# A change to a kernel

A Trainium2 kernel in raw Bass. Each change is traced through the code before it is run; then its result is given, and at the end why.

## The inputs

From the reference program:

~~~python
D_MODEL = 1024
BATCH = 1
SEQ = 256
DEPTH = 2
DEC_BATCH = 8
DEC_SEQ = 4
PAST_LEN = 1024
PAGE_SIZE = 128
N_A_LAYERS = DEPTH // 2
N_B_LAYERS = DEPTH - N_A_LAYERS
EPS = 1e-6
NEG = -1e30
CHUNK = 128
D_AV = 2 * D_MODEL
A_GROUPS = 8
A_GROUP_DIM = D_AV // A_GROUPS
HEAD_DIM = 64
WINDOWS = (128, 512, 2048)
DILATIONS = (1, 4, 16)
N_GROUPS_B = len(WINDOWS)
HPG = 4
N_HEADS_B = N_GROUPS_B * HPG
ATT_W = N_HEADS_B * HEAD_DIM
PEER_HEADS = 8
N_KEYS = 128
N_EXPERTS = N_KEYS * N_KEYS
D_QUERY = 256
D_HALF = D_QUERY // 2
PEER_TOPK = 16
PEER_BLOCK = 256
kernel_name = "yoco_gmlp_dilated_peer_step"
_drawn_inputs = setup_inputs
def setup_inputs(seed: int = 0) -> dict:
    key = jax.random.key(seed)
    ks = jax.random.split(key, 24)
    f32 = jnp.float32
    def nrm(k, shape, scale):
        return jax.random.normal(k, shape, f32) * scale
    def gain(k, shape):
        return 1.0 + 0.05 * jax.random.normal(k, shape, f32)
    lens = [min(w, PAST_LEN) for w in WINDOWS]
    return {
        'x_prompt': nrm(ks[0], (BATCH, SEQ, D_MODEL), 1.0),
        'x_sample': nrm(ks[1], (DEC_BATCH, DEC_SEQ, D_MODEL), 1.0),
        'cache_kv_w128': nrm(ks[2], (DEC_BATCH, lens[0], 2, HPG, HEAD_DIM), 1.0),
        'cache_kv_w512': nrm(ks[3], (DEC_BATCH, lens[1], 2, HPG, HEAD_DIM), 1.0),
        'cache_kv_w2048': nrm(ks[4], (DEC_BATCH, lens[2], 2, HPG, HEAD_DIM), 1.0),
        'a_norm': gain(ks[5], (N_A_LAYERS, D_MODEL)),
        'a_w_in': nrm(ks[6], (N_A_LAYERS, D_MODEL, 2 * D_AV), D_MODEL ** -0.5),
        'a_v_norm': gain(ks[7], (N_A_LAYERS, D_AV)),
        'a_w_s': nrm(ks[8], (N_A_LAYERS, A_GROUPS, CHUNK, CHUNK), 0.5 * CHUNK ** -0.5),
        'a_b_s': 1.0 + 0.1 * jax.random.normal(ks[9], (N_A_LAYERS, A_GROUPS, CHUNK), f32),
        'a_w_out': nrm(ks[10], (N_A_LAYERS, D_AV, D_MODEL), D_AV ** -0.5),
        'kv_norm': gain(ks[11], (D_MODEL,)),
        'w_kv': nrm(ks[12], (D_MODEL, 2 * ATT_W), D_MODEL ** -0.5),
        'b_norm': gain(ks[13], (N_B_LAYERS, D_MODEL)),
        'b_w_q': nrm(ks[14], (N_B_LAYERS, D_MODEL, ATT_W), D_MODEL ** -0.5),
        'b_w_o': nrm(ks[15], (N_B_LAYERS, ATT_W, D_MODEL), ATT_W ** -0.5),
        'ffn_norm': gain(ks[16], (DEPTH, D_MODEL)),
        'peer_w_q': nrm(ks[17], (DEPTH, D_MODEL, PEER_HEADS * D_QUERY), D_MODEL ** -0.5),
        'peer_sub_keys': nrm(ks[18], (DEPTH, 2, N_KEYS, D_HALF), D_HALF ** -0.5),
        'peer_u': nrm(ks[19], (DEPTH, N_EXPERTS, D_MODEL), D_MODEL ** -0.5),
        'peer_v': nrm(ks[20], (DEPTH, N_EXPERTS, D_MODEL), PEER_HEADS ** -0.5),
        'final_norm': gain(ks[21], (D_MODEL,)),
    }
def setup_inputs(seed=0):
    import zlib
    import numpy as np
    out = dict(_drawn_inputs(seed))
    spreads = {}
    factors = {'b_norm': 3.868}
    for name, (base, spread) in spreads.items():
        noise = np.random.default_rng([zlib.crc32(name.encode()), seed]).standard_normal(out[name].shape)
        drawn = base * np.exp(spread * noise) if base else spread * noise
        out[name] = __import__('jax').numpy.asarray(drawn.astype(out[name].dtype))
    for name, factor in factors.items():
        out[name] = (out[name] * factor).astype(out[name].dtype)
    return out
~~~

## The kernel

This version passes the check below. Parts that the changes do not touch are left out, as marked.

~~~python
from contextlib import ExitStack
import numpy as np
import concourse.bass as bass
from concourse import mybir
F32 = mybir.dt.float32
U32 = mybir.dt.uint32
ACT = mybir.ActivationFunctionType
ALU = mybir.AluOpType
AXX = mybir.AxisListType.X
P = 128
D = 1024
DC = D // P
NPROMPT, NB, NS = 256, 8, 4
NSAMP = NB * NS
T = NPROMPT + NSAMP
TILES = [(0, 128), (128, 128), (256, 32)]
EPS = 1e-6
DAV = 2 * D
FC = DAV // P
AG = 8
HP = 16
PH = 8
TOP = 16
NK = 128
NQ = 4
EQ = NK // NQ
GT = 8
NGG = T // GT
NG, HPG, HD = 3, 4, 64
WINDOWS = (128, 512, 2048)
DILS = (1, 4, 16)
NHB = NG * HPG
AW = NHB * HD
AC = AW // P
PAST = 1024
SLOPES = [float(np.float32(2.0 ** (-8.0 * (i + 1) / NHB))) for i in range(NHB)]
CK = [128, 128, 64]
CS = [1, 4, 4]
COFF = [0, 256, 1280]
KV = 2304
SCOLS = sum(CK) + NG * NSAMP
BLK = 2048
R = 4
BIG = -3.0e38
TO_ACT = [("u", FC), ("v", 12), ("q0", HP), ("s0", 12), ("U0", NK),
          ("k", AC), ("vn", 9), ("qb", AC), ("qn", 2), ("sp", 2), ("so", 1), ("pp", 20),
          ("q1", HP), ("s1", 12), ("U1", NK)]
TO_DVE = [("na", 1), ("gate", FC), ("wo", DC), ("n0", 1), ("e0", 3), ("GV0", NQ * (NGG + DC)),
          ("nb", 1), ("qk", 48), ("sc", 3), ("ps", 24), ("ob", DC), ("n1", 1), ("e1", 3),
          ("GV1", NQ * (NGG + DC)), ("nf", 1)]
def starts(stages):
    at, out = 0, {}
    for name, n in stages:
        out[name] = at
        at += n
    return out
def build(nc, i, o):
    A0, D0 = starts(TO_ACT), starts(TO_DVE)
    with ExitStack() as ctx:
        def sb(name, shape, dt=F32):
            return ctx.enter_context(nc.sbuf_tensor(name, shape, dt))
        def sem(name):
            return ctx.enter_context(nc.semaphore(name))
        xT = sb("xT", [P, DC, T])
        hT = sb("hT", [P, DC, T])
        rs = sb("rs", [P, 3, T])
        stat = sb("stat", [P, 16])
        ring = sb("ring", [P, R, BLK])
        wide = sb("wide", [P, 16 * T])
        mid = sb("mid", [P, 3 * DAV])
        big = sb("big", [P, 2 * EQ * T])
        work = sb("work", [P, 5632])
        slots = sb("slots", [P, 3, 3 * P])
        ident = sb("ident", [P, P])
        iota = sb("iota", [P, P])
        ones = sb("ones", [P, P])
        gains = sb("gains", [P, 6, DC])
        skT = sb("skT", [P, 2, 2, NK])
        sbias = sb("sbias", [P, SCOLS])
        ps = ctx.enter_context(nc.psum_tensor("ps", [P, 8, 512], F32))
        def view(t, at, *shape, parts=P):
            n = int(np.prod(shape))
            v = t[0:parts, at:at + n]
            if len(shape) == 1:
                return v
            names = "abcd"[:len(shape)]
            return v.rearrange(f"p ({' '.join(names)}) -> p {' '.join(names)}",
                               **{c: s for c, s in zip(names, shape)})
# ... lines 89 to 99 left out
        S = view(big, EQ * T, HP, NK)
# ... lines 101 to 107 left out
        pos12 = work[:, 1024:1280].bitcast(U32).rearrange("p (a b) -> p a b", a=2)
        posf = view(work, 1280, 2, PH * TOP)
        gs = view(work, 1536, 3 * PH, TOP)
        gsum = view(work, 1920, 3 * PH)
        grec = view(work, 1944, 3 * PH)
        eg = view(work, 1968, 3, 3, P)
        hot1 = view(work, 0, 4 * GT, NK)
        hot2 = view(work, 4 * GT * NK, 4 * GT, EQ)
        C = view(big, 0, 2, EQ, T)
        aq = view(wide, 0, AC, T)
        ak = view(wide, AC * T, AC, T)
        Sk = view(wide, 2 * AC * T, NG, P)
        Ss = view(wide, 2 * AC * T + 384, SCOLS)
        av = view(mid, 0, 3, AW)
# ... lines 122 to 130 left out
        blocks_begun = sem("blocks_begun")
        x_loaded, consts_loaded, mix_loaded = sem("x_loaded"), sem("consts_loaded"), sem("mix_loaded")
        act_full, act_free = sem("act_full"), sem("act_free")
        dve_full, dve_free = sem("dve_full"), sem("dve_free")
        ones_set = sem("ones_set")
        x_ready = sem("x_ready")
        squares = sem("squares")
        ms_ready, root_ready = sem("ms_ready"), sem("root_ready")
        h_ready = sem("h_ready")
        v_square, v_ready, ws_ready, ug_ready = sem("v_square"), sem("v_ready"), sem("ws_ready"), sem("ug_ready")
        exp_in, exp_out = sem("exp_in"), sem("exp_out")
        slot_ready, hot_ready = sem("slot_ready"), sem("hot_ready")
        dstep = sem("dstep")
        vc_loaded, dist_loaded = sem("vc_loaded"), sem("dist_loaded")
        k_landed = [sem("k_landed0"), sem("k_landed1")]
        k_used = sem("k_used")
        sm_in, sm_exp, sm_out = sem("sm_in"), sem("sm_exp"), sem("sm_out")
        pp_in, pp_exp, pp_out = sem("pp_in"), sem("pp_exp"), sem("pp_out")
        moved = sem("moved")
        av_saved, kv_saved, out_done = sem("av_saved"), sem("kv_saved"), sem("out_done")
        block = ctx.enter_context(nc.Block())
        @block.sync
        def _(sp):
            sp.dma_start(xT[:], i["xT"]).then_inc(x_loaded, 16)
            n = 0
            for name in ("w_in_u", "w_in_v", "w_out", "peer_q0", "U0", "V0", "w_k", "w_v", "w_q",
                         "w_o", "peer_q1", "U1", "V1"):
                if name.startswith("V"):
                    continue
                src = i[name]
                if name.startswith("U"):
                    vsrc = i["V" + name[1]]
                    per = 64 // NQ
                    order = [(src, 0)]
                    for q in range(NQ):
                        if q + 1 < NQ:
                            order.append((src, (q + 1) * per))
                        order.append((vsrc, q * per))
                    for s, b0 in order:
                        with sp.Fori(0, per // R) as it:
                            for r in range(R):
                                sp.wait_ge(blocks_begun, it * R + (n + r - R + 2))
                                sp.dma_start(ring[:, r, :], s[it * R + (b0 + r)]).then_inc(landed[r], 16)
                        n += per
                    continue
                for b in range(src.shape[0]):
                    if n >= R:
                        sp.wait_ge(blocks_begun, n - R + 2)
                    sp.dma_start(ring[:, n % R, :], src[b]).then_inc(landed[n % R], 16)
                    n += 1
        @block.gpsimd
        def _(pool):
            pool.memset(ones[:], 1.0)
            pool.memset(S3[:, 2, :], 0.0).then_inc(ones_set, 1)
            for t, s in ((ident[:], "ident"), (iota[:], "iota"), (gains[:], "gains"),
                         (skT[:], "skT"), (sbias[:], "sbias")):
                pool.dma_start(t, i[s]).then_inc(consts_loaded, 16)
            pool.dma_start(vgain, i["vgain"].partition_broadcast(P)).then_inc(mix_loaded, 16)
            pool.dma_start(bsp, i["bsp"].partition_broadcast(P)).then_inc(mix_loaded, 16)
            pool.dma_start(bss, i["bss"].partition_broadcast(P)).then_inc(mix_loaded, 16)
            pool.dma_start(wsp, i["wsp"]).then_inc(mix_loaded, 16)
            pool.dma_start(wss[0:NSAMP], i["wss"]).then_inc(mix_loaded, 16)
            pool.dma_start(maskp, i["maskp"]).then_inc(mix_loaded, 16)
            pool.dma_start(masks[0:NSAMP], i["masks"]).then_inc(mix_loaded, 16)
            pool.wait_ge(v_ready, 1)
            pool.dma_start(o["a_v_prompt"], v[:, 1, :]).then_inc(av_saved, 16)
            pool.dma_start(o["a_v_sample"], v[0:NSAMP, 2, :]).then_inc(av_saved, 16)
            pool.wait_ge(x_ready, 2)
            pool.dma_start(dist, i["dist"]).then_inc(dist_loaded, 16)
            cache = [i["cache0"], i["cache1"], i["cache2"]]
            def load_cache(dst, b, which, done):
                for g in range(NG):
                    n, s = CK[g], CS[g]
                    rows = cache[g][b].rearrange("(r s) k c -> r s k c", r=n)[:, 0:s, which, :]
                    d = dst[0:n, COFF[g]:COFF[g] + s * 256].rearrange("p (s c) -> p s c", s=s)
                    pool.dma_start(d, rows).then_inc(done, 16)
            for b in range(NB):
                if b >= 2:
                    pool.wait_ge(k_used, b - 1)
                load_cache(Kc[:, b % 2, :], b, 0, k_landed[b % 2])
                load_cache(Vc[:, b, :], b, 1, vc_loaded)
            pool.wait_ge(act_free, A0["qn"])
            pool.dma_start(o["kT"], ak).then_inc(kv_saved, 16)
            pool.dma_start(o["v_prompt"], av[:, 0:2, :]).then_inc(kv_saved, 16)
            pool.dma_start(o["v_sample"], av[0:NSAMP, 2, :]).then_inc(kv_saved, 16)
            pool.wait_ge(h_ready, 6)
            pool.dma_start(o["yT"], hT[:]).then_inc(out_done, 16)
            pool.wait_ge(av_saved, 16 * 2)
            pool.wait_ge(kv_saved, 16 * 3)
            pool.wait_ge(out_done, 16)
        @block.tensor
        def _(pe):
            state = {"block": 0}
            def arrived(n, i4=None, rounds=0):
                want = 16 * (n // R + 1)
                pe.wait_ge(landed[n % R], want if i4 is None else i4 * (16 * rounds) + want)
                return n % R
            def act_bank(stage, k):
                if k < 4:
                    if A0[stage] > 0:
                        pe.wait_ge(act_free, A0[stage])
                else:
                    pe.wait_ge(act_free, A0[stage] + k - 3)
                return k % 4
            def dve_bank(stage, k):
                if k < 4:
                    if D0[stage] > 0:
                        pe.wait_ge(dve_free, D0[stage])
                else:
                    pe.wait_ge(dve_free, D0[stage] + k - 3)
                return 4 + k % 4
            def mean_square(stage, nth):
                pe.wait_ge(squares, nth)
                b = dve_bank(stage, 0)
                for c in range(DC):
                    last = pe.matmul(ps[:, b, 0:T], ones[:], hT[:, c, :], start=(c == 0), stop=(c == DC - 1))
                last.then_inc(dve_full, 1)
# ... lines 248 to 286 left out
            for c in range(DC):
                r = arrived(state["block"])
                b = dve_bank("wo", c)
                for f in range(FC):
# ... lines 291 to 294 left out
                    if f == 0:
                        last.then_inc(blocks_begun, 1)
                last.then_inc(dve_full, 1)
                state["block"] += 1
            def peer(layer):
                mean_square(f"n{layer}", 2 + 2 * layer)
                pe.wait_ge(h_ready, 2 + 3 * layer)
                project(f"q{layer}", 8)
                pe.wait_ge(act_free, A0[f"s{layer}"])
                for m, (t0, tn) in enumerate(TILES):
                    for g4 in range(4):
                        b = act_bank(f"s{layer}", 4 * m + g4)
                        for j in range(4):
                            hp = 4 * g4 + j
                            last = pe.matmul(ps[0:tn, b, j * NK:(j + 1) * NK], qT[:, hp, t0:t0 + tn],
                                             skT[:, layer, hp % 2, :], start=True, stop=True)
                        last.then_inc(act_full, 1)
                def slot_transposes():
                    for m in range(3):
                        pe.wait_ge(slot_ready, layer + 1)
                        b = dve_bank(f"e{layer}", m)
                        for a in range(3):
                            last = pe.transpose(ps[:, b, a * P:(a + 1) * P], eg[:, m, a, :], ident[:])
                        last.then_inc(dve_full, 1)
                def up(q):
                    n0 = state["block"]
                    k0 = A0[f"U{layer}"] + q * EQ
                    with pe.Fori(0, EQ // 8) as it:
                        for j in range(8):
                            if j % 2 == 0:
                                r = arrived(n0 + j // 2, it, 1)
                            pe.wait_ge(act_free, it * 8 + (k0 + j - 3))
                            for c in range(DC):
                                at = ((j % 2) * DC + c) * P
                                last = pe.matmul(ps[:, j % 4, 0:T], ring[:, r, at:at + P], hT[:, c, :],
                                                 start=(c == 0), stop=(c == DC - 1))
                                if c == 0 and j % 2 == 0:
                                    last.then_inc(blocks_begun, 1)
                            last.then_inc(act_full, 1)
                    state["block"] += EQ // 2
                def gates(q):
                    k0 = D0[f"GV{layer}"] + q * NGG + max(q - 0, 0) * DC
                    h0 = (layer * NQ + q) * NGG
                    with pe.Fori(0, NGG // 4) as it:
                        for j in range(4):
                            pe.wait_ge(hot_ready, it * 4 + (h0 + j + 1))
                            pe.wait_ge(dve_free, it * 4 + (k0 + j - 3))
                            for t in range(GT):
                                last = pe.matmul(ps[:, 4 + j, t * EQ:(t + 1) * EQ], hot1[:, j * GT + t, :],
                                                 hot2[:, j * GT + t, :], start=True, stop=True)
                            last.then_inc(dve_full, 1)
                def down(q):
                    n0 = state["block"]
                    k0 = D0[f"GV{layer}"] + (q + 1) * NGG + q * DC
                    pe.wait_ge(dve_free, k0)
                    with pe.Fori(0, 2) as it:
                        for dc in range(4):
                            pe.wait_ge(dve_free, it * 4 + (k0 + dc - 3))
                            for hb in range(2):
                                r = arrived(n0 + 2 * dc + hb, it, 2)
                                for e in range(16):
                                    last = pe.matmul(ps[:, 4 + dc, 0:T], ring[:, r, e * P:(e + 1) * P],
                                                     C[:, q % 2, hb * 16 + e, :],
                                                     start=(hb == 0 and e == 0), stop=(hb == 1 and e == 15))
                                    if e == 0:
                                        last.then_inc(blocks_begun, 1)
                            last.then_inc(dve_full, 1)
                    state["block"] += 16
                up(0)
                slot_transposes()
                pe.wait_ge(dve_free, D0[f"GV{layer}"])
                for q in range(NQ):
                    gates(q)
                    if q + 1 < NQ:
                        up(q + 1)
                    down(q)
            peer(0)
            mean_square("nb", 3)
            pe.wait_ge(h_ready, 3)
            project("k", 3)
            for fg in range(3):
                r = arrived(state["block"])
                for m, (t0, tn) in enumerate(TILES):
                    b = act_bank("vn", 3 * fg + m)
                    for c in range(DC):
                        last = pe.matmul(ps[0:tn, b, 0:256], hT[:, c, t0:t0 + tn], ring[:, r, c * 256:(c + 1) * 256],
                                         start=(c == 0), stop=(c == DC - 1))
                        if m == 0 and c == 0:
                            last.then_inc(blocks_begun, 1)
                    last.then_inc(act_full, 1)
                state["block"] += 1
            pe.wait_ge(h_ready, 4)
            project("qb", 3)
            for k in range(2):
                b = act_bank("qn", k)
                for j in range(3):
                    last = pe.transpose(ps[0:NSAMP, b, j * P:(j + 1) * P], aq[:, 3 * k + j, NPROMPT:T], ident[:])
                last.then_inc(act_full, 1)
            pe.wait_ge(act_free, A0["sp"])
            for b_ in range(NB):
                for g in range(NG):
# ... lines 396 to 419 left out
            def prompt_scores(u):
                h, m = u // 2, u % 2
                row = (h % 2) * HD
                for g in range(NG):
                    b = dve_bank("ps", 3 * u + g)
                    pe.matmul(ps[:, b, 0:P * (m + 1)], aq[row:row + HD, 2 * g + h // 2, m * P:(m + 1) * P],
                              ak[row:row + HD, 2 * g + h // 2, 0:P * (m + 1)],
                              start=True, stop=True).then_inc(dve_full, 1)
# ... lines 428 to 497 left out
        def _(act):
            def full(stage, k):
                act.wait_ge(act_full, A0[stage] + k + 1)
                return k % 4
            def norm_part(nth):
                act.wait_ge(x_ready, nth - 1) if nth > 1 else act.wait_ge(x_loaded, 16)
                act.activation(hT[:], xT[:], ACT.Square).then_inc(squares, 1)
                act.wait_ge(ms_ready, nth if nth == 1 else nth + 1)
                act.activation(rs[:, 1, :], rs[:, 0, :], ACT.Sqrt).then_inc(root_ready, 1)
            act.wait_ge(ones_set, 1)
            norm_part(1)
            for c in range(FC):
                b = full("u", c)
                act.activation(uT[:, c, :], ps[:, b, 0:T], ACT.Gelu_apprx_tanh).then_inc(act_free, 1)
            for fg in range(4):
                for m, (t0, tn) in enumerate(TILES):
                    b = full("v", 3 * fg + m)
                    act.activation(v[0:tn, m, fg * 512:(fg + 1) * 512], ps[0:tn, b, :],
                                   ACT.Gelu_apprx_tanh).then_inc(act_free, 1)
            act.wait_ge(act_free, A0["q0"])
            act.wait_ge(moved, 1)
            for m, (t0, tn) in enumerate(TILES):
# ... lines 520 to 524 left out
            def peer(layer):
                norm_part(2 + 2 * layer)
                if layer == 1:
                    act.wait_ge(kv_saved, 16 * 3)
                for c in range(HP):
                    b = full(f"q{layer}", c)
                    act.activation(qT[:, c, :], ps[:, b, 0:T], ACT.Copy).then_inc(act_free, 1)
                def up(q):
                    k0 = A0[f"U{layer}"] + q * EQ
                    with act.Fori(0, EQ // 8) as it:
                        for j in range(8):
                            act.wait_ge(act_full, it * 8 + (k0 + j + 1))
                            act.activation(C[:, q % 2, it * 8 + j, :], ps[:, j % 4, 0:T],
                                           ACT.Gelu_apprx_tanh).then_inc(act_free, 1)
                if layer == 0:
                    act.wait_ge(av_saved, 16 * 2)
                for m, (t0, tn) in enumerate(TILES):
                    for g4 in range(4):
                        b = full(f"s{layer}", 4 * m + g4)
                        act.activation(S3[0:tn, m, g4 * 512:(g4 + 1) * 512], ps[0:tn, b, :], ACT.Copy).then_inc(act_free, 1)
                up(0)
                act.wait_ge(exp_in, layer + 1)
                act.activation(gs, gs, ACT.Exp).then_inc(exp_out, 1)
                for q in range(1, NQ):
                    up(q)
            peer(0)
            norm_part(3)
            for c in range(AC):
                b = full("k", c)
                act.activation(ak[:, c, :], ps[:, b, 0:T], ACT.Copy).then_inc(act_free, 1)
            for fg in range(3):
                for m, (t0, tn) in enumerate(TILES):
                    b = full("vn", 3 * fg + m)
                    act.activation(av[0:tn, m, fg * 256:(fg + 1) * 256], ps[0:tn, b, 0:256],
                                   ACT.Copy).then_inc(act_free, 1)
            for c in range(AC):
                b = full("qb", c)
                act.activation(aq[:, c, :], ps[:, b, 0:T], ACT.Copy, scale=HD ** -0.5).then_inc(act_free, 1)
            for k in range(2):
                b = full("qn", k)
                act.activation(qn[:, k * 384:(k + 1) * 384], ps[0:NSAMP, b, 0:384], ACT.Copy).then_inc(act_free, 1)
            act.wait_ge(sm_in, 1)
            act.activation(Ss, Ss, ACT.Exp, bias=stat[:, 9:10], accum_out=stat[:, 10:11]).then_inc(sm_exp, 1)
# ... lines 568 to 598 left out
        def _(dve):
            count = {"n": 0, "it": None, "per": 0}
            def link(ins):
                count["n"] += 1
                ins.then_inc(dstep, 1)
                it = count["it"]
                dve.wait_ge(dstep, count["n"] if it is None else it * count["per"] + count["n"])
            def loop(n, per, body):
                n0 = count["n"]
                with dve.Fori(0, n) as it:
                    count["it"], count["per"] = it, per
                    body(it)
                assert count["n"] == n0 + per, (count["n"] - n0, per)
                count["it"], count["n"] = None, n0 + n * per
            def full(stage, k):
                dve.wait_ge(dve_full, D0[stage] + k + 1)
                return 4 + k % 4
            def newton(r, ms, tmp):
                link(dve.tensor_tensor(tmp, r, r, ALU.mult))
                link(dve.tensor_tensor(tmp, tmp, ms, ALU.mult))
                link(dve.tensor_scalar(tmp, tmp, -0.5, 1.5, ALU.mult, ALU.add))
                link(dve.tensor_tensor(r, r, tmp, ALU.mult))
            def norm(stage, nth_root, gain):
                b = full(stage, 0)
                dve.tensor_scalar(rs[:, 0, :], ps[:, b, 0:T], 1.0 / D, EPS, ALU.mult, ALU.add).then_inc(dve_free, 1)
                dve.wait_ge(dve_free, D0[stage] + 1)
                dve.engine_nop().then_inc(ms_ready, 1)
                dve.wait_ge(root_ready, nth_root)
                link(dve.reciprocal(rs[:, 2, :], rs[:, 1, :]))
                newton(rs[:, 2, :], rs[:, 0, :], rs[:, 1, :])
                scaled(gain)
            def scaled(gain):
                for c in range(DC):
                    last = dve.scalar_tensor_tensor(out=hT[:, c, :], in0=xT[:, c, :], scalar=gains[:, gain, c:c + 1],
                                                    in1=rs[:, 2, :], op0=ALU.mult, op1=ALU.mult)
                last.then_inc(h_ready, 1)
            def add_chunks(stage):
                for c in range(DC):
                    b = full(stage, c)
                    dve.tensor_tensor(xT[:, c, :], xT[:, c, :], ps[:, b, 0:T], ALU.add).then_inc(dve_free, 1)
                dve.wait_ge(dve_free, D0[stage] + DC)
                dve.engine_nop().then_inc(x_ready, 1)
            dve.memset(stat[:], 1.0).then_inc(moved, 1)
            dve.wait_ge(consts_loaded, 16 * 5)
            dve.wait_ge(x_loaded, 16)
            norm("na", 1, 0)
            dve.wait_ge(mix_loaded, 16 * 7)
            dve.tensor_tensor(wsp, wsp, maskp.unsqueeze(1).broadcast_to((P, AG, P)), ALU.mult)
            dve.tensor_tensor(wss[0:NSAMP], wss[0:NSAMP],
                              masks[0:NSAMP].unsqueeze(1).broadcast_to((NSAMP, AG, NSAMP)), ALU.mult).then_inc(ws_ready, 1)
            dve.wait_ge(v_square, 1)
            dve.tensor_scalar(stat[:, 3:6], stat[:, 0:3], 1.0 / DAV, EPS, ALU.mult, ALU.add).then_inc(ms_ready, 1)
            dve.wait_ge(root_ready, 2)
            link(dve.reciprocal(stat[:, 9:12], stat[:, 6:9]))
# ... lines 653 to 656 left out
            last.then_inc(v_ready, 1)
            dve.wait_ge(act_free, FC)
            for c in range(FC):
                b = full("gate", c)
# ... lines 661 to 664 left out
                link(dve.tensor_tensor(ps[:, b, NPROMPT:T], ps[:, b, NPROMPT:T], bss[:, g, :], ALU.add))
                dve.tensor_tensor(uT[:, c, :], uT[:, c, :], ps[:, b, 0:T], ALU.mult).then_inc(dve_free, 1)
                dve.wait_ge(dve_free, D0["gate"] + c + 1)
                dve.engine_nop().then_inc(ug_ready, 1)
            add_chunks("wo")
            def peer(layer):
                norm(f"n{layer}", 3 + 2 * layer, 1 if layer == 0 else 4)
                def take_wait():
                    dve.memset(stat[:, 15:16], 0.0)
# ... lines 674 to 692 left out
                def route(m):
# ... lines 694 to 706 left out
                    for s in range(2):
# ... lines 708 to 712 left out
                        link(dve.tensor_reduce(eg[:, bass.ds(m, 1), s, :], eq, AXX, ALU.add))
                dve.wait_ge(act_free, A0[f"U{layer}"])
                loop(3, 1 + 3 + 1 + 1 + 3 + 1 + 2 + 6, route)
                dve.wait_ge(dstep, count["n"])
                dve.engine_nop().then_inc(exp_in, 1)
                dve.wait_ge(exp_out, layer + 1)
                link(dve.tensor_reduce(gsum, gs, AXX, ALU.add))
                link(dve.reciprocal(grec, gsum))
                for m in range(3):
                    last = dve.tensor_tensor(eg[:, m, 2, :].rearrange("p (h k) -> p h k", h=PH),
                                             gs[:, m * PH:(m + 1) * PH, :],
                                             grec[:, m * PH:(m + 1) * PH].unsqueeze(2).broadcast_to((P, PH, TOP)), ALU.mult)
                last.then_inc(slot_ready, 1)
                for m in range(3):
                    b = full(f"e{layer}", m)
                    dve.tensor_copy(slots[:, :, m * P:(m + 1) * P],
                                    ps[:, b, 0:3 * P].rearrange("p (a b) -> p a b", a=3)).then_inc(dve_free, 1)
                dve.wait_ge(dve_free, D0[f"e{layer}"] + 3)
                def gates(q):
                    k0 = D0[f"GV{layer}"] + q * (NGG + DC)
                    dve.wait_ge(act_free, A0[f"U{layer}"] + (q + 1) * EQ)
                    def apply(it, j):
                        dve.wait_ge(dve_full, it * 4 + (k0 + j + 1))
                        dst = C[:, q % 2, :, bass.ds(it * (4 * GT) + j * GT, GT)]
                        src = ps[:, 4 + j, 0:GT * EQ].rearrange("p (t e) -> p e t", t=GT)
                        dve.tensor_tensor(dst, dst, src, ALU.mult).then_inc(dve_free, 1)
                    with dve.Fori(0, NGG // 4) as it:
                        for j in range(4):
                            for t in range(GT):
                                s = j * GT + t
                                tok = it * (4 * GT) + s
                                dve.tensor_scalar(hot1[:, s, :], iota[:], slots[:, 0, bass.ds(tok, 1)],
                                                  slots[:, 2, bass.ds(tok, 1)], ALU.is_equal, ALU.mult)
                                last = dve.tensor_scalar(hot2[:, s, :], iota[:, q * EQ:(q + 1) * EQ],
                                                         slots[:, 1, bass.ds(tok, 1)], None, ALU.is_equal)
                            last.then_inc(hot_ready, 1)
                            if j:
                                apply(it, j - 1)
                        apply(it, 3)
                def add_down(q):
                    k0 = D0[f"GV{layer}"] + q * (NGG + DC) + NGG
                    with dve.Fori(0, 2) as it:
                        for dc in range(4):
                            dve.wait_ge(dve_full, it * 4 + (k0 + dc + 1))
                            dst = xT[:, bass.ds(it * 4 + dc, 1), :]
                            dve.tensor_tensor(dst, dst, ps[:, 4 + dc:5 + dc, 0:T], ALU.add).then_inc(dve_free, 1)
                for q in range(NQ):
                    gates(q)
                    add_down(q)
                dve.wait_ge(dve_free, D0[f"GV{layer}"] + NQ * (NGG + DC))
                dve.engine_nop().then_inc(x_ready, 1)
            peer(0)
            norm("nb", 4, 2)
            dve.wait_ge(act_free, A0["qb"])
            scaled(3)
            for b_ in range(NB):
                dve.wait_ge(k_landed[b_ % 2], 16 * NG * (b_ // 2 + 1))
                for g in range(NG):
                    n = CK[g]
                    for pr in range(2):
# ... lines 773 to 778 left out
                        dve.tensor_tensor(prod[0:n, 8 * pr:8 * pr + 8, :].rearrange("p (a h) e -> p a (h e)", a=2),
                                          keys, ps[0:n, b, :].rearrange("p (a b) -> p a b", a=2),
                                          ALU.mult).then_inc(dve_free, 1)
                    dve.wait_ge(dve_free, D0["qk"] + (b_ * NG + g) * 2 + 2)
                    out = Sk[0:n, g, :].rearrange("p (h t) -> p t h", h=HPG)[:, NS * b_:NS * b_ + NS, :]
                    last = dve.tensor_reduce(out, prod[0:n].rearrange("p (t h) e -> p t h e", h=HPG), AXX, ALU.add)
# ... lines 785 to 821 left out
def _lhs_blocks(w):
    m = w.shape[1] // 256
    return w.reshape(8, 128, m, 2, 128).transpose(2, 1, 3, 0, 4).reshape(m, 128, 2048)
def _constants():
    r = np.arange(128)
    out = {"ident": np.eye(128), "iota": np.tile(r, (128, 1)), "maskp": r[:, None] <= r[None, :]}
# ... lines 828 to 851 left out
def _layout(a):
# ... lines 853 to 863 left out
    i["wss"] = np.tile(ws[:, :4, :4].transpose(2, 0, 1), (8, 1, 8))
    i["bsp"] = a["a_b_s"][0]
    i["bss"] = np.tile(a["a_b_s"][0][:, :4], (1, 8))
# ... lines 867 to 880 left out
_OUTS = {"yT": (128, 8, 288), "a_v_prompt": (128, 2048), "a_v_sample": (32, 2048), "kT": (128, 6, 288),
         "v_prompt": (128, 2, 768), "v_sample": (32, 768)}
def kernel(**inputs):
# ... lines 884 to 887 left out
    ins = {k: nc.dram_tensor(f"in_{k}", v.shape, mybir.dt.from_np(v.dtype), kind="ExternalInput").ap()
           for k, v in laid.items()}
    outs = {k: nc.dram_tensor(f"out_{k}", s, F32, kind="ExternalOutput").ap() for k, s in _OUTS.items()}
# ... lines 891 to 902 left out
~~~

## The check

Each version is built for the chip and then run in the instruction-level simulator with its race detector on. The run must end, and the outputs must be finite and agree with the reference within bounds. A version can fail by a data race, a semaphore race, a deadlock, NaN or inf, wrong values, a read of memory that it has not written, or a refusal by the build. The simulator fills memory that was never written with NaN and refuses most reads of bytes that still belong to an earlier tile.

## Change 1, to the kernel above

~~~diff
--- before.py
+++ after.py
@@ -26,6 +26,11 @@
 EQ = NK // NQ
 GT = 8
 NGG = T // GT
+AFTER = (2, 2, 2, 3, 2, 2, 2, 3)
+HALF = sum(AFTER)
+LEAD = 2
+RH = 3
+CREDIT = 3
 NG, HPG, HD = 3, 4, 64
 WINDOWS = (128, 512, 2048)
 DILS = (1, 4, 16)
@@ -45,9 +50,9 @@
 TO_ACT = [("u", FC), ("v", 12), ("q0", HP), ("s0", 12), ("U0", NK),
           ("k", AC), ("vn", 9), ("qb", AC), ("qn", 2), ("sp", 2), ("so", 1), ("pp", 20),
           ("q1", HP), ("s1", 12), ("U1", NK)]
-TO_DVE = [("na", 1), ("gate", FC), ("wo", DC), ("n0", 1), ("e0", 3), ("GV0", NQ * (NGG + DC)),
+TO_DVE = [("na", 1), ("gate", FC), ("wo", DC), ("n0", 1), ("e0", 3), ("V0", NQ * DC),
           ("nb", 1), ("qk", 48), ("sc", 3), ("ps", 24), ("ob", DC), ("n1", 1), ("e1", 3),
-          ("GV1", NQ * (NGG + DC)), ("nf", 1)]
+          ("V1", NQ * DC), ("nf", 1)]
 def starts(stages):
     at, out = 0, {}
     for name, n in stages:
@@ -70,6 +75,8 @@
         mid = sb("mid", [P, 3 * DAV])
         big = sb("big", [P, 2 * EQ * T])
         work = sb("work", [P, 5632])
+        picked = sb("picked", [P, RH * GT])
+        carrier = sb("carrier", [P, RH])
         slots = sb("slots", [P, 3, 3 * P])
         ident = sb("ident", [P, P])
         iota = sb("iota", [P, P])
@@ -111,8 +118,8 @@
         gsum = view(work, 1920, 3 * PH)
         grec = view(work, 1944, 3 * PH)
         eg = view(work, 1968, 3, 3, P)
-        hot1 = view(work, 0, 4 * GT, NK)
-        hot2 = view(work, 4 * GT * NK, 4 * GT, EQ)
+        hot1 = view(work, 0, RH, GT, NK)
+        hot2 = view(work, RH * GT * NK, RH, GT, EQ)
         C = view(big, 0, 2, EQ, T)
         aq = view(wide, 0, AC, T)
         ak = view(wide, AC * T, AC, T)
@@ -139,7 +146,10 @@
         h_ready = sem("h_ready")
         v_square, v_ready, ws_ready, ug_ready = sem("v_square"), sem("v_ready"), sem("ws_ready"), sem("ug_ready")
         exp_in, exp_out = sem("exp_in"), sem("exp_out")
-        slot_ready, hot_ready = sem("slot_ready"), sem("hot_ready")
+        slot_ready = sem("slot_ready")
+        picked_ready = sem("picked_ready")
+        hot1_ready, hot2_ready = sem("hot1_ready"), sem("hot2_ready")
+        gate_full, gate_free = sem("gate_full"), sem("gate_free")
         dstep = sem("dstep")
         vc_loaded, dist_loaded = sem("vc_loaded"), sem("dist_loaded")
         k_landed = [sem("k_landed0"), sem("k_landed1")]
@@ -161,11 +171,11 @@
                 if name.startswith("U"):
                     vsrc = i["V" + name[1]]
                     per = 64 // NQ
-                    order = [(src, 0)]
+                    order = [(src, 0), (src, per)]
                     for q in range(NQ):
-                        if q + 1 < NQ:
-                            order.append((src, (q + 1) * per))
                         order.append((vsrc, q * per))
+                        if q + 2 < NQ:
+                            order.append((src, (q + 2) * per))
                     for s, b0 in order:
                         with sp.Fori(0, per // R) as it:
                             for r in range(R):
@@ -180,6 +190,7 @@
                     n += 1
         @block.gpsimd
         def _(pool):
+            pool.memset(picked[:], 0.0).then_inc(hot1_ready, 1)
             pool.memset(ones[:], 1.0)
             pool.memset(S3[:, 2, :], 0.0).then_inc(ones_set, 1)
             for t, s in ((ident[:], "ident"), (iota[:], "iota"), (gains[:], "gains"),
@@ -195,6 +206,22 @@
             pool.wait_ge(v_ready, 1)
             pool.dma_start(o["a_v_prompt"], v[:, 1, :]).then_inc(av_saved, 16)
             pool.dma_start(o["a_v_sample"], v[0:NSAMP, 2, :]).then_inc(av_saved, 16)
+            def one_hots(layer):
+                pool.wait_ge(dve_free, D0[f"e{layer}"] + 3)
+                rounds = NGG // RH
+                with pool.Fori(0, NQ * rounds) as it:
+                    at = layer * NQ * rounds
+                    pool.wait_ge(hot1_ready, it * RH + (at * RH + 1))
+                    pool.tensor_copy(picked[:], slots[:, 0, bass.ds((it % rounds) * (RH * GT), RH * GT)]).then_inc(picked_ready, 1)
+                    pool.wait_ge(picked_ready, it + (at + 1))
+                    for r in range(RH):
+                        pool.wait_ge(gate_free, it * RH + (at * RH + r + CREDIT - RH + 1))
+                        pool.tensor_tensor(carrier[:, r:r + 1], ones[:, 0:1], ones[:, 0:1], ALU.add)
+                        for t in range(GT):
+                            last = pool.tensor_scalar(hot1[:, r, t, :], iota[:], picked[:, r * GT + t:r * GT + t + 1],
+                                                      None, ALU.is_equal)
+                        last.then_inc(hot1_ready, 1)
+            one_hots(0)
             pool.wait_ge(x_ready, 2)
             pool.dma_start(dist, i["dist"]).then_inc(dist_loaded, 16)
             cache = [i["cache0"], i["cache1"], i["cache2"]]
@@ -213,6 +240,7 @@
             pool.dma_start(o["kT"], ak).then_inc(kv_saved, 16)
             pool.dma_start(o["v_prompt"], av[:, 0:2, :]).then_inc(kv_saved, 16)
             pool.dma_start(o["v_sample"], av[0:NSAMP, 2, :]).then_inc(kv_saved, 16)
+            one_hots(1)
             pool.wait_ge(h_ready, 6)
             pool.dma_start(o["yT"], hT[:]).then_inc(out_done, 16)
             pool.wait_ge(av_saved, 16 * 2)
@@ -316,58 +344,63 @@
                         for a in range(3):
                             last = pe.transpose(ps[:, b, a * P:(a + 1) * P], eg[:, m, a, :], ident[:])
                         last.then_inc(dve_full, 1)
-                def up(q):
+                def gate_groups(q, first, n, it):
+                    nth = layer * NQ + q
+                    for j in range(first, first + n):
+                        pe.wait_ge(hot1_ready, it * HALF + (nth * NGG + j + 2))
+                        pe.wait_ge(hot2_ready, it * HALF + (nth * (NGG + LEAD) + j + 1))
+                        pe.wait_ge(gate_free, it * HALF + (nth * NGG + j - 1 + CREDIT))
+                        for t in range(GT):
+                            last = pe.matmul(ps[:, 6 + j % 2, t * EQ:(t + 1) * EQ], hot1[:, j % RH, t, :],
+                                             hot2[:, j % RH, t, :], start=True, stop=True)
+                        last.then_inc(gate_full, 1)
+                def up(q, gq=None):
                     n0 = state["block"]
                     k0 = A0[f"U{layer}"] + q * EQ
-                    with pe.Fori(0, EQ // 8) as it:
-                        for j in range(8):
-                            if j % 2 == 0:
-                                r = arrived(n0 + j // 2, it, 1)
-                            pe.wait_ge(act_free, it * 8 + (k0 + j - 3))
-                            for c in range(DC):
-                                at = ((j % 2) * DC + c) * P
-                                last = pe.matmul(ps[:, j % 4, 0:T], ring[:, r, at:at + P], hT[:, c, :],
-                                                 start=(c == 0), stop=(c == DC - 1))
-                                if c == 0 and j % 2 == 0:
+                    with pe.Fori(0, 2) as it:
+                        for bl in range(8):
+                            r = arrived(n0 + bl, it, 2)
+                            for j in range(2 * bl, 2 * bl + 2):
+                                pe.wait_ge(act_free, it * 16 + (k0 + j - 3))
+                                for c in range(DC):
+                                    at = ((j % 2) * DC + c) * P
+                                    last = pe.matmul(ps[:, j % 4, 0:T], ring[:, r, at:at + P], hT[:, c, :],
+                                                     start=(c == 0), stop=(c == DC - 1))
+                                    if c == 0 and j % 2 == 0:
+                                        last.then_inc(blocks_begun, 1)
+                                last.then_inc(act_full, 1)
+                            if gq is not None:
+                                gate_groups(gq, sum(AFTER[:bl]), AFTER[bl], it)
+                    state["block"] += EQ // 2
+                def down(q, gq=None):
+                    n0 = state["block"]
+                    k0 = D0[f"V{layer}"] + q * DC
+                    pe.wait_ge(gate_free, (layer * NQ + q + 1) * NGG + CREDIT)
+                    with pe.Fori(0, 2) as it:
+                        for bl in range(8):
+                            dc, hb = bl // 2, bl % 2
+                            if hb == 0:
+                                pe.wait_ge(dve_free, it * 4 + (k0 + dc - 1))
+                            r = arrived(n0 + bl, it, 2)
+                            for e in range(16):
+                                last = pe.matmul(ps[:, 4 + dc % 2, 0:T], ring[:, r, e * P:(e + 1) * P],
+                                                 C[:, q % 2, hb * 16 + e, :],
+                                                 start=(hb == 0 and e == 0), stop=(hb == 1 and e == 15))
+                                if e == 0:
                                     last.then_inc(blocks_begun, 1)
-                            last.then_inc(act_full, 1)
-                    state["block"] += EQ // 2
-                def gates(q):
-                    k0 = D0[f"GV{layer}"] + q * NGG + max(q - 0, 0) * DC
-                    h0 = (layer * NQ + q) * NGG
-                    with pe.Fori(0, NGG // 4) as it:
-                        for j in range(4):
-                            pe.wait_ge(hot_ready, it * 4 + (h0 + j + 1))
-                            pe.wait_ge(dve_free, it * 4 + (k0 + j - 3))
-                            for t in range(GT):
-                                last = pe.matmul(ps[:, 4 + j, t * EQ:(t + 1) * EQ], hot1[:, j * GT + t, :],
-                                                 hot2[:, j * GT + t, :], start=True, stop=True)
-                            last.then_inc(dve_full, 1)
-                def down(q):
-                    n0 = state["block"]
-                    k0 = D0[f"GV{layer}"] + (q + 1) * NGG + q * DC
-                    pe.wait_ge(dve_free, k0)
-                    with pe.Fori(0, 2) as it:
-                        for dc in range(4):
-                            pe.wait_ge(dve_free, it * 4 + (k0 + dc - 3))
-                            for hb in range(2):
-                                r = arrived(n0 + 2 * dc + hb, it, 2)
-                                for e in range(16):
-                                    last = pe.matmul(ps[:, 4 + dc, 0:T], ring[:, r, e * P:(e + 1) * P],
-                                                     C[:, q % 2, hb * 16 + e, :],
-                                                     start=(hb == 0 and e == 0), stop=(hb == 1 and e == 15))
-                                    if e == 0:
-                                        last.then_inc(blocks_begun, 1)
-                            last.then_inc(dve_full, 1)
+                            if hb == 1:
+                                last.then_inc(dve_full, 1)
+                            if gq is not None:
+                                gate_groups(gq, sum(AFTER[:bl]), AFTER[bl], it)
                     state["block"] += 16
                 up(0)
                 slot_transposes()
-                pe.wait_ge(dve_free, D0[f"GV{layer}"])
+                pe.wait_ge(dve_free, D0[f"V{layer}"])
+                up(1, 0)
                 for q in range(NQ):
-                    gates(q)
-                    if q + 1 < NQ:
-                        up(q + 1)
-                    down(q)
+                    down(q, q + 1 if q + 1 < NQ else None)
+                    if q + 2 < NQ:
+                        up(q + 2)
             peer(0)
             mean_square("nb", 3)
             pe.wait_ge(h_ready, 3)
@@ -536,8 +569,6 @@
                             act.wait_ge(act_full, it * 8 + (k0 + j + 1))
                             act.activation(C[:, q % 2, it * 8 + j, :], ps[:, j % 4, 0:T],
                                            ACT.Gelu_apprx_tanh).then_inc(act_free, 1)
-                if layer == 0:
-                    act.wait_ge(av_saved, 16 * 2)
                 for m, (t0, tn) in enumerate(TILES):
                     for g4 in range(4):
                         b = full(f"s{layer}", 4 * m + g4)
@@ -639,6 +670,7 @@
                 dve.wait_ge(dve_free, D0[stage] + DC)
                 dve.engine_nop().then_inc(x_ready, 1)
             dve.memset(stat[:], 1.0).then_inc(moved, 1)
+            dve.engine_nop().then_inc(gate_free, CREDIT)
             dve.wait_ge(consts_loaded, 16 * 5)
             dve.wait_ge(x_loaded, 16)
             norm("na", 1, 0)
@@ -728,38 +760,49 @@
                     dve.tensor_copy(slots[:, :, m * P:(m + 1) * P],
                                     ps[:, b, 0:3 * P].rearrange("p (a b) -> p a b", a=3)).then_inc(dve_free, 1)
                 dve.wait_ge(dve_free, D0[f"e{layer}"] + 3)
-                def gates(q):
-                    k0 = D0[f"GV{layer}"] + q * (NGG + DC)
+                def one_hot_group(q, j, it):
+                    s = j % RH
+                    tok = j * GT if it is None else it * (HALF * GT) + j * GT
+                    link(dve.tensor_tensor(hot2[:, s], iota[:, q * EQ:(q + 1) * EQ].unsqueeze(1).broadcast_to((P, GT, EQ)),
+                                           slots[:, 1, bass.ds(tok, GT)].unsqueeze(2).broadcast_to((P, GT, EQ)),
+                                           ALU.is_equal))
+                    dve.tensor_tensor(hot2[:, s], hot2[:, s],
+                                      slots[:, 2, bass.ds(tok, GT)].unsqueeze(2).broadcast_to((P, GT, EQ)),
+                                      ALU.mult).then_inc(hot2_ready, 1)
+                def gate_groups(q, first, n, it):
+                    nth = layer * NQ + q
+                    for j in range(first, first + n):
+                        dve.wait_ge(gate_full, it * HALF + (nth * NGG + j + 1))
+                        dst = C[:, q % 2, :, bass.ds(it * (HALF * GT) + j * GT, GT)]
+                        src = ps[:, 6 + j % 2, 0:GT * EQ].rearrange("p (t e) -> p e t", t=GT)
+                        dve.tensor_tensor(dst, dst, src, ALU.mult).then_inc(gate_free, 1)
+                        one_hot_group(q, j + LEAD, it)
+                def before_gates(q):
                     dve.wait_ge(act_free, A0[f"U{layer}"] + (q + 1) * EQ)
-                    def apply(it, j):
-                        dve.wait_ge(dve_full, it * 4 + (k0 + j + 1))
-                        dst = C[:, q % 2, :, bass.ds(it * (4 * GT) + j * GT, GT)]
-                        src = ps[:, 4 + j, 0:GT * EQ].rearrange("p (t e) -> p e t", t=GT)
-                        dve.tensor_tensor(dst, dst, src, ALU.mult).then_inc(dve_free, 1)
-                    with dve.Fori(0, NGG // 4) as it:
-                        for j in range(4):
-                            for t in range(GT):
-                                s = j * GT + t
-                                tok = it * (4 * GT) + s
-                                dve.tensor_scalar(hot1[:, s, :], iota[:], slots[:, 0, bass.ds(tok, 1)],
-                                                  slots[:, 2, bass.ds(tok, 1)], ALU.is_equal, ALU.mult)
-                                last = dve.tensor_scalar(hot2[:, s, :], iota[:, q * EQ:(q + 1) * EQ],
-                                                         slots[:, 1, bass.ds(tok, 1)], None, ALU.is_equal)
-                            last.then_inc(hot_ready, 1)
-                            if j:
-                                apply(it, j - 1)
-                        apply(it, 3)
-                def add_down(q):
-                    k0 = D0[f"GV{layer}"] + q * (NGG + DC) + NGG
-                    with dve.Fori(0, 2) as it:
-                        for dc in range(4):
-                            dve.wait_ge(dve_full, it * 4 + (k0 + dc + 1))
-                            dst = xT[:, bass.ds(it * 4 + dc, 1), :]
-                            dve.tensor_tensor(dst, dst, ps[:, 4 + dc:5 + dc, 0:T], ALU.add).then_inc(dve_free, 1)
+                    for j in range(LEAD):
+                        one_hot_group(q, j, None)
+                def quarter(q, gq):
+                    k0 = None if q is None else D0[f"V{layer}"] + q * DC
+                    def body(it):
+                        for bl in range(8):
+                            if gq is not None and q is None:
+                                gate_groups(gq, sum(AFTER[:bl]), AFTER[bl], it)
+                            if q is not None:
+                                if bl % 2:
+                                    dc = bl // 2
+                                    dve.wait_ge(dve_full, it * 4 + (k0 + dc + 1))
+                                    dst = xT[:, bass.ds(it * 4 + dc, 1), :]
+                                    dve.tensor_tensor(dst, dst, ps[:, 4 + dc % 2:5 + dc % 2, 0:T],
+                                                      ALU.add).then_inc(dve_free, 1)
+                                if gq is not None:
+                                    gate_groups(gq, sum(AFTER[:bl]), AFTER[bl], it)
+                    if gq is not None:
+                        before_gates(gq)
+                    loop(2, HALF if gq is not None else 0, body)
+                quarter(None, 0)
                 for q in range(NQ):
-                    gates(q)
-                    add_down(q)
-                dve.wait_ge(dve_free, D0[f"GV{layer}"] + NQ * (NGG + DC))
+                    quarter(q, q + 1 if q + 1 < NQ else None)
+                dve.wait_ge(dve_free, D0[f"V{layer}"] + NQ * DC)
                 dve.engine_nop().then_inc(x_ready, 1)
             peer(0)
             norm("nb", 4, 2)
~~~

### Trace

1. Hunks in order.
- Constants: `AFTER`, `HALF`=18, `LEAD`=2, `RH`=3, `CREDIT`=3.
- `TO_DVE`: `GV*` becomes `V*` with NQ*DC=32.
- SBUF: `picked` [128,24] and `carrier` [128,3] added.
- `hot1`, `hot2` become three-slot views of `work`.
- Semaphores: `picked_ready`, `hot1_ready`, `hot2_ready`, `gate_full`, `gate_free` replace `hot_ready`.
- Sync: block order for U and V.
- Pool: a memset of `picked`, then `one_hots(0)` and `one_hots(1)`.
- PE: `gate_groups`, `up`, `down`; gates in banks 6 and 7, down in banks 4 and 5.
- ACT: `act.wait_ge(av_saved, 16 * 2)` removed before the S3 writes of layer 0.
- DVE: a nop giving 3 credits; `one_hot_group`, `gate_groups`, `quarter`.

2. Space. The words per partition are 2304+2304+864+16+8192+4608+6144+18432+5632+1152+384+48+512+416 = 51008. Adding 27 gives 51035, or 204,140 bytes. The usable size is about 212,992, so it fits.

3. Does the ring order match? Sync loads U0, U1, V0, U2, V1, U3, V2, V3 in runs of 16. PE runs `up(0)`, `up(1, 0)`, `down(0)`, `up(2)`, `down(1)`, `up(3)`, `down(2)`, `down(3)`. `arrived(n0 + bl, it, 2)` adds 32 per trip of 8 blocks, which is two rounds of R=4. It matches.

4. Pool counts. `hot1_ready` starts at 1 from the `picked` memset. With G the global group, the copy waits for `it * RH + (at * RH + 1)`, so every earlier group has finished reading `picked`. `picked_ready` then reaches it+at+1 before the scalar reads. The gate wait comes to G+1.
- G=0: the nop supplies 3.
- G=3: 4 is needed, so group 0 has been multiplied and slot 0 is free.
- G=143: 144 is needed, so group 140 has been applied.
- Layer 1 begins at 144, with 147 on the semaphore.

The copy's last range is 11*24 to 288, inside 384. Both `ones` and `iota` were filled before `dve_free` can reach e0+3. All `picked` operands are SBUF and Pool touches no PSUM. `carrier` is only written, and the next round's writes come after the `hot1_ready` wait.

5. Does `hot1` or `hot2` overwrite `eg`? `hot1` covers words 0 to 3072, `hot2` 3072 to 3840, and `eg` 1968 to 3120. Pool waits on `dve_free, D0[e]+3`, which follows the copies out of the transposes. DVE waits for the same value. This closes.

6. `hot2` counts. Each quarter produces 2+36=38 groups, as `nth * (NGG + LEAD) + j + 1` expects. The surplus groups 36 and 37 read tokens up to 304. `slots` has 384 columns, all copied from the three transposes. Group j+2 reuses the slot of j-1, and DVE has already waited for `gate_full` of j. At a quarter's start, slots 0 and 1 are rewritten and PE waits for the later count, nth*38+1. The mask is followed by `link` before the in-place multiply. No reuse hazard shows.

7. PSUM gate banks. PE group j waits for `gate_free` nth*36+j+2, which means j-2 has been applied, and j-2 was the last user of bank 6+j%2. With HALF=18, both j%2 and j%3 repeat correctly at it=1. `down` needs k0+dc-1: for dc=0 of a later quarter, chunk 6 has left bank 4. For dc=2, chunk 0 has left it. `down` also waits for `gate_free` at (nth+1)*36+3, so C is fully multiplied. The banks in use at once differ.

8. Deadlock? At bl=0 in `up(1, 0)`, PE needs hot2 groups 0 and 1, made in `before_gates(0)` after `up(0)` is evacuated. Group 2 follows DVE gate 0, and so on. In `down(0, 1)`, PE signals `dve_full` for dc=0 before groups 2 and 3, and DVE takes them in that order. The last trip ends with groups 33 to 35. `down(3)` has no gates and the DVE loop has per=0. With gates there are 18 links per trip, matching `loop(2, HALF, body)`. Pool issues the kv output DMAs before `one_hots(1)`, so ACT's `kv_saved` wait can be met. No cycle appears.

9. C slots. ACT fills C[:, q%2] for `up(q+2)` only after PE matmuls that follow `down(q)`. PE matmuls complete in program order by the Trainium skill's TensorE page. `up(1)` writes C[:, 1], which shares `big` with `S`, after ACT's `exp_in` wait. Closed.

10. The removed ACT wait. Pool issues `pool.dma_start(o["a_v_prompt"], v[:, 1, :])` and the sample DMA, each with `.then_inc(av_saved, 16)`. Layer 0 then writes `S3[0:tn, m, ...]`. Do S3 and `v` share bytes? Both definitions are left out. `mid` is 3*DAV=6144 words, exactly the size of `v` (3 x 2048) and of S3 (3 x 16 x 128). `av` is a view of `mid`, and layer 1 waits for `kv_saved` before its S3 writes. S3[:, 2] is zeroed once, and `av` occupies only words 0 to 2304, so it leaves the words at 4096 and above alone. S3 in `big` above `S` would fit in size, but C would then overwrite that zeroed part. The old wait also stood directly before the S3 writes. The printed evidence points to S3 and `v` both lying over `mid`.

11. Does anything else order the output DMA before those writes? Pool's remaining `av_saved` wait is at the very end. `one_hots(0)` waits for DVE, not for the DMAs. ACT passes through `x_ready`, `ms_ready`, `act_full` for q0 and s0, and none of these is raised by the two DMAs. `v_ready` only permits them to be issued. The Trainium skill's DMA page gives the completion semaphore as the ordering an author has. A DMA issued long before usually finishes in time, so the values may well be right, but the read of v[:, 1, :] and the ACT write of S3[:, 1] are unordered. That is what a race detector reports.

12. Weighing. The new pipeline's counts close. Its semaphore increment of 3 on a nop and its `it % rounds` index depend on the builder, with nothing printed against them. The fault met first is the lost `av_saved` wait: layer-0 scores overwrite `v` with no order after its save. The doubt is the unseen definition of S3. The forecast is a data race.

Verdict before the run: it fails with a data race (chance of passing: 22 in 100).

### Result

The version failed with a data race.

~~~text
RaceCondition: Single-core race (core 0)
WRITE(mid) without proper synchronization with prior op READ(mid) that updates av_saved to 16, but this WRITE only waited on av_saved >= 0. The prior op is SDMA packets on SWDGE queue 0 (qPoolDynamic) engines 0,1,2,3,4,5,6,7,8,9,10,11,12,13,14,15 (#12 on engine 0).
Prior Instruction I-947 :  PL DMACopy wait:S[v_ready]>=1 out=[dt.float32@out_a_v_prompt_set:[[2048, 128], [1, 2048]]] in=[dt.float32@mid_set+2048:[[6144, 128], [1, 2048]]] queue=qPoolDynamic mode=Copy oob_is_err=True cce_op=AluOpType.bypass single_packet=False ant_dge_precooked=False  update:S[av_saved]+=16
Current Instruction I-7891 : ACT Activation wait:S[act_full]>=49 out=[dt.float32@mid_set+2048:[[6144, 128], [1, 512]]] in=[dt.float32@ps_set:[[4096, 128], [1, 512]], 0, 1, 0] func=ActivationFunctionType.Copy  update:S[act_free]++1
~~~

## Trying a fix

Steps 10 and 11 found it: I-947 saves v[:, 1, :] from mid word 2048, and ACT's I-7891, at act_full>=49 the first score write of m=1, overwrites it with av_saved waited only to 0. Restoring the deleted wait to 32 also covers the sample save.

~~~diff
--- before.py
+++ after.py
@@ -570,4 +570,6 @@
                             act.activation(C[:, q % 2, it * 8 + j, :], ps[:, j % 4, 0:T],
                                            ACT.Gelu_apprx_tanh).then_inc(act_free, 1)
+                if layer == 0:
+                    act.wait_ge(av_saved, 16 * 2)
                 for m, (t0, tn) in enumerate(TILES):
                     for g4 in range(4):
~~~

The full count of 32 means that both saves have finished before any layer-0 score write. Pool issues both before one_hots(0), so the wait can be met and adds no cycle. The space total is unchanged. The remaining risk is a fault in the new gate pipeline that this early race hid, such as a slot reuse or the loop-held counts; traced through the code, those counts close. Chance of passing: 82 in 100.

The patched version passed the check.

The run confirms that the restored wait removes the reported race and that the new gate pipeline passes with it; the patched version was not run on a chip. The patch cures the fault and keeps the rest of the change. It gives up the overlap of the saves with the m=0 score copies, which write words that neither save reads; a wait before the m=1 copies would likely do.

## Why change 1 failed

The rule is from the Trainium skill's DMA page: the full completion count is the ordering an author has. `v_ready` only lets the saves be issued. Before the change, `act.wait_ge(av_saved, 16 * 2)` protected these lines. On a chip, too, nothing orders the pair, so a late DMA could save scores in place of `v`; how often is not run.

The trace in hindsight. The forecast was right, and by the real cause. Step 10 decided it, from the removed wait, and step 11 found no other order; both hold.

Step 10 rested on left-out definitions of `v` and S3 and inferred the overlap from sizes; the message, with the same tensor and offset on both sides, settles it. Step 12's doubts, the increment of 3 on a nop and the `it % rounds` index, are settled as far as the simulator goes, since the patched version keeps both and passed. No second fault showed.

To carry over. When a restructuring drops a wait on an output DMA's semaphore, find what next writes the buffer that DMA reads, here through another view of `mid`, and check that some remaining wait still implies the DMA's full completion count.
